# A change to a kernel

A Trainium2 kernel in raw Bass. Each change is traced through the code before it is run; then its result is given, and at the end why.

## The inputs

From the reference program:

~~~python
D_MODEL = 1024
BATCH = 1
SEQ = 256
DEPTH = 2
DEC_BATCH = 8
DEC_SEQ = 8
PAST_LEN = 2048
PAGE_SIZE = 128
N_EVEN = (DEPTH + 1) // 2
N_ODD = DEPTH // 2
RET_HEADS = 4
RET_DK = D_MODEL // 8
RET_DV = D_MODEL // 8
ML_HEADS = 4
ML_DK = D_MODEL // 8
ML_DV = D_MODEL // 8
ML_CONV = 4
HG_HEADS = 8
HG_DK = D_MODEL // 8
HG_DV = D_MODEL // 8
D_FF = 2816
N_EXPERTS = 8
TOP_K = 2
D_FF_EXPERT = 2816
RET_CHUNK = 128
ML_CHUNK = 128
HG_CHUNK = 16
ROPE_BASE = 10000.0
EPS = 1e-6
FORGET_BIAS_LO = 3.0
FORGET_BIAS_HI = 6.0
RET_W = RET_HEADS * RET_DV
ML_W = ML_HEADS * ML_DV
HG_W = HG_HEADS * HG_DV
AB_SPLITS = (RET_HEADS * RET_DK, RET_HEADS * RET_DK, RET_W, RET_W,
             ML_HEADS * ML_DK, ML_HEADS * ML_DK, ML_W, ML_W, ML_HEADS, ML_HEADS)
AB_IN = sum(AB_SPLITS)
C_SPLITS = (HG_HEADS * HG_DK, HG_HEADS * HG_DK, HG_W, HG_W)
C_IN = sum(C_SPLITS)
kernel_name = 'hybrid_retnet_mlstm_hgrn2_moe_step'
~~~

The reference program's inputs, by name, type and shape:

~~~text
x_prompt: float32 [1, 256, 1024]
x_sample: float32 [8, 8, 1024]
state_ret: float32 [1, 8, 4, 128, 128]
state_mlstm_c: float32 [1, 8, 4, 128, 128]
state_mlstm_n: float32 [1, 8, 4, 128]
state_mlstm_m: float32 [1, 8, 4]
state_conv: float32 [1, 8, 3, 1024]
state_hgrn: float32 [1, 8, 8, 128, 128]
ln_mix: float32 [2, 1024]
ln_ffn: float32 [2, 1024]
ln_final: float32 [1024]
w_in_ab: float32 [1, 1024, 4104]
b_gates_ab: float32 [1, 8]
conv_w_ab: float32 [1, 4, 1024]
conv_b_ab: float32 [1, 1024]
ret_gn: float32 [1, 512]
ml_gn: float32 [1, 512]
w_out_ab: float32 [1, 1024, 1024]
w_in_c: float32 [1, 1024, 4096]
hg_lower: float32 [2, 1024]
hg_gn: float32 [1, 1024]
w_out_c: float32 [1, 1024, 1024]
w_ffn_gate: float32 [1, 1024, 2816]
w_ffn_up: float32 [1, 1024, 2816]
w_ffn_down: float32 [1, 2816, 1024]
w_router: float32 [1, 1024, 8]
b_router: float32 [1, 8]
w_moe_gate: float32 [1, 8, 1024, 2816]
w_moe_up: float32 [1, 8, 1024, 2816]
w_moe_down: float32 [1, 8, 2816, 1024]
~~~

## The kernel

This version passes the check below. Parts that the changes do not touch are left out, as marked.

~~~python
import math
from contextlib import ExitStack
import numpy as np
import concourse.bass as bass
from concourse import mybir
F32 = mybir.dt.float32
I32 = mybir.dt.int32
F32R = mybir.dt.float32r
ALU = mybir.AluOpType
ACT = mybir.ActivationFunctionType
AX = mybir.AxisListType
P = 128
D = 1024
KD = D // P
TP = 256
NB, TS = 8, 8
SMP = NB * TS
NT = TP + SMP
# ... lines 19 to 21 left out
DH = 128
# ... lines 23 to 38 left out
CHW = [1024, 1024, 768]
NCH = 3
NUNIT = 35
SLOT_OF = [int(s) for s in "01230123012301230123012301230120312"]
# ... lines 43 to 48 left out
BIG = 1024.0
GAMMA = [1.0 - 2.0 ** (-5.0 - h) for h in range(H4)]
GROUP = {"rq": 0, "rk": 1, "rv": 2, "rg": 3, "mq": 4, "mk": 5, "mv": 6, "mo": 7}
AB_STEPS = [(w.rstrip("0123456789"), int("0" + w.lstrip("abcdefghijklmnopqrstuvwxyz_"))) for w in """
    rq gates rk rope0 rope1 columns rv score0 score1 mq0 mq1 along weigh0 mq2 along weigh1 conv0 center0 conv1
    silu0 mq3 state0 wh wl wh state1 conv2 wl score2 conv3 silu1 mk0 mk1 silu2 wh silu3 score3 weigh2 mk2
    along weigh3 silu4 wl state2 conv4 mv0 conv5 mk3 state3 conv6 wh silu5 shift4 wh mv1 wl silu6 mv2 mv3
    conv7 center1 silu7 wl mv4 score4 mv5 mo0 weigh4 wh shift5 mo1 state4 wl score5 wh center2 wl mo2
    finish4 weigh5 finish5 center3 center4 conv_out rg0 state5 center5 var0 root0 shift6 score6 mo3 weigh6
    mix0 mix1 wh mix2 gate0 wl rg1 shift7 finish6 score7 mix3 gate1 wh state6 mix4 mix5 wl center6 weigh7
    rg2 finish7 gate2 rg3 center7 gate3 h4 h5 state7 h0 h1 h2 h3
""".split()]
AB_HIGH = [u for name, u in AB_STEPS if name == "h"]
C_GROUP = {"f": 2, "q": 0, "g": 6}
C_STEPS = [(w.rstrip("0123456789"), int("0" + w.lstrip("abcdefghijklmnopqrstuvwxyz_"))) for w in """
    f0 wh wl wh ms f1 forget0 f2 wh f3 ln0 wl forget1 forget2 forget3 q0 q1 wh wl scan0 q2 q3 f4 xa0 da1 f5 xa1
    pa0 wh wl la0 da2 la1 pa1 xa2 wl da3 pa2 xa3 rt f6 la2 f7 wh pa3 da4 da5 xa4 la3 la4 xa5 pa4 forget4 wl da6
    q4 forget5 sig1 pa5 forget6 la5 q5 xa6 la6 wh pa6 forget7 ln1 da7 scan1 xa7 q6 q7 wl la7 pa7 silu1 end0
# ... lines 67 to 75 stand in the diff
for _name, _width in (("ident", P), ("ones", P), ("inv_d", P), ("eps", 1), ("pick", 16), ("center", P),
                      ("cos", NT), ("sin", NT), ("decay", H4 * 320), ("qdec", H4 * SMP), ("kdec", 3 * H4),
                      ("mmask", 192), ("reset", NT), ("minrow", NT), ("level", 7 * P),
                      ("bmask", NB), ("hmask", NB // 2), ("rowbase", 3 * NE), ("tri", P), ("tie", 64), ("slot", CAP)):
    CONST[_name] = (_at, _width)
    _at += _width
NCONST = _at
NFIRST = CONST["pick"][0]
PRM = {}
_at = 0
for _name, _rows in (("ln_mix", 16), ("ln_ffn", 16), ("conv_w", 32), ("conv_b", 8),
                     ("ret_gn", 4), ("ml_gn", 4), ("hg_lower", 16), ("hg_gn", 8)):
    PRM[_name] = _at
    _at += _rows
NPRM = _at
def constants():
    c = np.zeros((P, NCONST), np.float32)
    def put(name, value):
# ... lines 94 to 110 left out
    scale = DH ** -0.5
# ... lines 112 to 117 left out
    for h, g in enumerate(GAMMA):
        decay[:, h, :TP] = np.where(t >= s, g ** np.maximum(t - s, 0), 0) * scale
        decay[:SMP, h, TP:] = np.where(same, g ** np.maximum(t8 - s8, 0), 0) * scale
        qdec[:, h, :] = (g ** (np.arange(SMP) % TS + 1.0))[None, :] * scale
# ... lines 122 to 150 left out
def trunk_kernel(nc, A, O):
    with ExitStack() as ctx:
# ... lines 153 to 155 left out
        def S(name):
            if name not in sems:
                sems[name] = ctx.enter_context(nc.semaphore(name))
            return sems[name]
        banks = [ctx.enter_context(nc.psum_tensor(f"bank{i}", [P, 512], F32)) for i in range(8)]
        base = -(-nc.sbuf_base // 32) * 32
        RING = (DSTAGE + 2 * DSPLIT) * UNIT
        ring = sb("ring", [P, RING])
        hT = sb("hT", [P, KD, NT])
        arena = sb("arena", [P, 26880])
        AT_RING, AT_HT, AT_ARENA = 0, RING, RING + KD * NT
        def parts(name, at, *shape):
            assert at % 8 == 0
            return nc.alloc_sbuf_tensor_at(name, [P, *shape], F32R, offset=base + 4 * at)
# ... lines 170 to 210 left out
        HEADS = ((0, 1, 2, 3, 4, 5), (6, 7))
        SQH = {"hn0": [region(NT * u, NT) for u in range(KD)],
               "hn1": [region(5120 + NT * u, NT) for u in range(KD)]}
        ROT = region(13824, H4, NT)
        CUM = region(5120, KD, NT)
        LV = [[region(18176 + (2 * s + i) * 4 * NT, 4, NT) for i in range(2)] for s in range(2)]
        PH = region(23296, HG, 448)
        OH = region(0, KD, NT)
        XN = region(0, 3, D)
        PN = region(3072, P)
        CN = region(3200, D)
        NN = region(4224, P)
        CT = region(20256, KD, 27)
        CO = arena[0:27, 16480:16480 + D]
        CARRY = region(26672, KD, 24)
        FTH, FTL = parts("ff_hi", AT_ARENA, FT, NT), parts("ff_lo", AT_ARENA + FT * NT, FT, NT)
        NSG = 4
        SG = region(14080, NSG, NT)
        SQF = {"n1": region(0, KD, NT), "n2": region(20736, KD, NT), "n3": region(7680, KD, NT)}
# ... lines 230 to 235 stand in the diff
        XS, YS = region(4096, D), region(5120, D)
        AN, SL = region(6144, CH), region(7168, CH)
        AT_AT = {0: 0, 1: CH, 2: 0}
        ATH, ATL = parts("at_hi", AT_ARENA + 8192, 2 * CH), parts("at_lo", AT_ARENA + 8192 + 2 * CH, 2 * CH)
        XGH, XGL = parts("xg_hi", AT_HT, KD, CAP), parts("xg_lo", AT_HT + 1024, KD, CAP)
        STAGE = region(12544, NSTAGE, UNIT)
        SLOT_AT = [AT_RING + 2 * UNIT * i for i in range(NSPLIT - 1)] + [AT_ARENA]
        WH = [parts(f"w_hi_{i}", at, UNIT) for i, at in enumerate(SLOT_AT)]
        WL = [parts(f"w_lo_{i}", at + UNIT, UNIT) for i, at in enumerate(SLOT_AT)]
        FREE_TABLES = CONST["cos"][0]
        Y2 = cst[:, FREE_TABLES:FREE_TABLES + 3 * D].rearrange("p (i d) -> p i d", d=D)
        YN = Y2
        U_R = cst[:, FREE_TABLES:FREE_TABLES + KD * NT].rearrange("p (k n) -> p k n", n=NT)
        Y1, XA, GAIN = region(12544, 3, D), region(15616, 3, D), region(4096, D)
        part_units = lambda kind, c: [(kind, c, q) for q in range(CHW[c] // 256 if kind == "d" else KD // 2)]
        UNITS = [u for kind, c in (("g", 0), ("u", 0), ("g", 1), ("u", 1), ("d", 0), ("g", 2), ("u", 2), ("d", 1), ("d", 2))
                 for u in part_units(kind, c)]
# ... lines 253 to 262 left out
        def bank_columns(c):
            return [(g, slice(g * 512, min((g + 1) * 512, CHW[c]))) for g in range(2)]
# ... lines 265 to 313 left out
        WGH, WGL = parts("wgate_hi", AT_ARENA + 20472, KD, GROW), parts("wgate_lo", AT_ARENA + 20472 + KD * GROW, KD, GROW)
# ... lines 315 to 319 left out
        RTOK = sb("RTOK", [P, 3])
# ... lines 321 to 324 left out
        DWH = [parts(f"dense_hi_{i}", AT_RING + (DSTAGE + 2 * i) * UNIT, UNIT) for i in range(DSPLIT)]
        DWL = [parts(f"dense_lo_{i}", AT_RING + (DSTAGE + 2 * i + 1) * UNIT, UNIT) for i in range(DSPLIT)]
# ... lines 327 to 336 left out
        plan = [(kind, c, half) for kind, order in (("ab", AB_ORDER), ("oab", range(2)), ("ffn", range(NFC)),
                                                    ("fd", range(KD)), ("c", C_ORDER), ("oc", range(2)))
# ... lines 339 to 362 left out
        def after_fill(eng, name):
            kind, n = ticket[name]
            eng.wait_ge(filled[kind], n + 1)
        def after_empty(eng, name):
            kind, n = ticket[name]
            eng.wait_ge(emptied[kind], n + 1)
# ... lines 369 to 380 left out
        def _(pe):
# ... lines 382 to 514 left out
            def head_variances(tag, g):
                b = open_bank("act")
                for n, u in enumerate(HEADS[g]):
                    if tag == "hn0":
                        after_empty(pe, ("cen", u))
                    else:
                        pe.wait_ge(S("hn1_squares"), u + 1)
                    ins = mm(b[0:KD, 0:NT], C("pick")[:, KD - 1 - n:2 * KD - 1 - n], SQH[tag][u],
                             start=(n == 0), stop=(n == len(HEADS[g]) - 1))
                close_bank("act", ins, (tag, "var", g))
            def head_scale(tag, u):
                g = 0 if u in HEADS[0] else 1
                pe.wait_ge(S(tag + "_scales"), g + 1)
                b = open_bank("dve" if g == 0 else "act")
                ins = mm(b[:, 0:NT], spread_row(HEADS[g].index(u)), rows[:, g, :], start=True, stop=True)
                close_bank("dve" if g == 0 else "act", ins, (tag, "scale", u))
# ... lines 531 to 553 left out
            HA = (HH, HL_A)
# ... lines 555 to 604 left out
            def state_samples(layer, u):
# ... lines 606 to 608 left out
                for g in range(2):
                    b = open_bank("dve")
                    rows_g = slice(g * SMP // 2, (g + 1) * SMP // 2)
                    for h in range(2):
                        at = slice(2 * h, 2 * h + 2)
# ... lines 614 to 658 left out
            for n, (name, u) in enumerate(AB_STEPS):
# ... lines 660 to 700 left out
                elif name == "center":
                    center(u)
                elif name == "var":
                    head_variances("hn0", u)
                elif name == "mix":
                    head_scale("hn0", u)
                elif name == "conv_out":
                    conv_rows()
            head_variances("hn0", 1)
            def n_rows():
                pe.wait_ge(S("n_out"), 1)
                b = open_bank("act")
                ins = nc.tensor.transpose(b[0:36, 0:P], NOUT, ident)
                close_bank("act", ins, "n_out")
            def projection_out(kind, src, heads):
                out = {"oab": "mix0_h", "oc": "mix1_h"}[kind]
                order = [*AB_HIGH, *HEADS[1]] if kind == "oab" else range(KD)
# ... lines 718 to 728 stand in the diff
                                       n == 0, n == KD - 1)
                        if n == KD - 1:
                            close_bank("dve", ins, (kind, j))
                used_unit((kind, 0, 0), "dve", (kind, 1))
                for k in range(2, KD):
                    if k % 2 == 0:
                        w = need_unit(kind, k // 4, k % 4 // 2)
                    gemm_tile(w, k % 2 * P, src, "dve", (kind, k), KD)
                    if k % 2:
                        used_unit((kind, k // 4, k % 4 // 2), "dve", (kind, k))
            part.update(act="tail_act", dve="tail_dve")
            projection_out("oab", HA, "hn0")
            HF = (HH_F, HL_F)
            for f in range(FT):
                key = ("ffn", f // 2, f % 2)
                w = need_unit(*key)
                gemm_tile(w, 0, HF, "dve", ("fg", f), KD, "n1_h" if f == 0 else None)
# ... lines 746 to 764 left out
            HC = (HH, HL_C)
            def same_scores(s):
# ... lines 767 to 771 left out
                for h in range(4 * s, 4 * s + 4, 2):
                    b = open_bank("dve")
                    for j in range(2):
                        for i in range(2):
                            at = slice(i * P, (i + 1) * P)
# ... lines 777 to 784 left out
            def level_scores(s, j):
# ... lines 786 to 793 left out
                for h in range(0, 4, 2):
                    b = open_bank("dve")
                    for q in range(2):
                        for i in range(2):
                            at = slice(i * P, (i + 1) * P)
# ... lines 799 to 807 left out
            for n, (name, u) in enumerate(C_STEPS):
# ... lines 809 to 821 left out
                elif name == "varc":
                    head_variances("hn1", u)
                elif name == "mixc":
                    head_scale("hn1", u)
                elif name == "ms":
                    mean_squares("n2")
                elif name == "rt":
                    token_roots("n2")
                elif name == "v":
                    key = ("c", 4 + u // 6, u // 3 % 2)
                    token_block(need_unit(*key), HC, key, ("V", 1, u // 6), u % 3)
                elif name in ("la", "lb"):
                    if u == 0:
                        same_scores("ab".index(name[1]))
                    else:
                        level_scores("ab".index(name[1]), 8 - u)
                elif name == "turn":
                    pe.wait_ge(S("hgrn_kend"), u // 4 + 1)
                    turn_keys(1, u)
                elif name == "out":
                    after_empty(pe, (("V", 1, u // 4), u % 4 // 2, 2))
                    piece_along(outputs(1, u, PH[:, u, :], lambda: after_empty(pe, ("lv", u // 4, 0)), Q[:, u, TP:NT]))
                elif name == "state":
# ... lines 845 to 852 stand in the diff
                if k == 4:
                    mean_squares("n3")
                pe.wait_ge(S("n3_value"), k + 1)
                ins = mm(b[0:NE, 0:NT], wrt[:, k, :], U_R[:, k, :], start=(k == 0), stop=(k == KD - 1))
                if k < CREDIT:
                    ins.then_inc(S("unit_used"), 1)
            close_bank("dve", ins, "logit_rows")
            token_roots("n3")
            pe.wait_ge(S("logits_ready"), 1)
            b = open_bank("dve")
            for i, (t0, tn) in enumerate(BLK):
                ins = nc.tensor.transpose(b[0:tn, i * NE:(i + 1) * NE], LGT[:, t0:t0 + tn], ident[0:NE, 0:NE])
            close_bank("dve", ins, "logits")
            for i, (t0, tn) in enumerate(BLK):
                for g in range(2):
                    b = open_bank("act")
                    for k in range(4):
                        ins = nc.tensor.transpose(b[0:tn, k * P:(k + 1) * P], U_R[:, 4 * g + k, t0:t0 + tn], ident)
# ... lines 871 to 882 left out
            def spread():
                for g in range(2):
                    for m in range(4):
                        at = slice((4 * g + m) * P, (4 * g + m + 1) * P)
                        ins = nc.tensor.transpose(banks[g][:, m * CAP:(m + 1) * CAP], XS[:, at], ident)
                    ins.then_inc(S("xg_full"), 1)
            def first_block():
                pe.wait_ge(S("first_slots"), 3)
                for g in range(2):
                    for m in range(4):
                        at = slice((4 * g + m) * P, (4 * g + m + 1) * P)
                        for i, (t0, tn) in enumerate(BLK):
                            ins = mm(banks[2 + g][:, m * CAP:(m + 1) * CAP], HN[:, i, at], ONE[:, i, :],
# ... lines 896 to 907 left out
            def expert_round(it, last):
                def gate_or_up(kind, c, q):
# ... lines 910 to 917 left out
                    wh, wl = [w[SLOT_OF[p]][:, 0:unit_size(p)].rearrange("p (k n) -> p k n", n=CHW[c]) for w in (WH, WL)]
                    for j in range(2):
                        k = 2 * q + j
                        for g, at in bank_columns(c):
                            out = banks[(0 if kind == "g" else 2) + g][:, 0:at.stop - at.start]
                            ins = product3(out, (XGH[:, k, :], XGL[:, k, :]), (wh[:, j, at], wl[:, j, at]),
# ... lines 924 to 931 left out
                def down(c, r):
# ... lines 933 to 938 left out
                    wh, wl = [w[SLOT_OF[p]][:, :].rearrange("p (j n) -> p j n", n=D) for w in (WH, WL)]
                    for j in range(2):
                        ff = slice(AT_AT[c] + (2 * r + j) * P, AT_AT[c] + (2 * r + j + 1) * P)
                        for g in range(2):
                            at = slice(g * 512, (g + 1) * 512)
                            ins = product3(banks[4 + g][:, :], (ATH[:, ff], ATL[:, ff]), (wh[:, j, at], wl[:, j, at]),
# ... lines 945 to 976 left out
        def _(sp):
# ... lines 978 to 981 left out
            def load_dense(n):
# ... lines 983 to 987 left out
                if key == "ffn":
                    at = slice(c * FC + half * P, c * FC + half * P + P)
# ... lines 990 to 999 left out
                else:
                    at = slice(c * 512 + half * 256, c * 512 + (half + 1) * 256)
                    src = {"ab": w_ab, "oab": w_oab, "c": w_c, "oc": w_oc}[key][:, :, at]
# ... lines 1003 to 1044 left out
            after_fill(sp, ("oc", KD - 1))
# ... lines 1046 to 1072 left out
        def _(act):
# ... lines 1074 to 1079 left out
            def take(name):
                after_fill(act, name)
# ... lines 1082 to 1099 left out
            def split_dense():
# ... lines 1101 to 1106 left out
                fn(unit_flat(n, DWH), unit_flat(n, DST), ACT.Copy).then_inc(S("dense_hi"), 1)
            def high_of(tag, src, k, hi):
                act.wait_ge(S(tag + "_value"), k + 1)
                fn(hi[:, k, :], src[:, k, :], ACT.Copy).then_inc(S(tag + "_hi"), 1)
            def high(tag, src):
                for k in range(KD):
                    high_of(tag, src, k, HH)
# ... lines 1114 to 1130 left out
            fn(RS[:, :], RS[:, :], ACT.Sqrt, scale=1.0 / D, bias=C("eps")).then_inc(S("token_roots"), 1)
            free(fn(prm[:, :], take("prm")[:, 0:NPRM], ACT.Copy))
# ... lines 1133 to 1136 left out
            fn(CARRY.rearrange("p k n -> p (k n)"), b[:, 0:192], ACT.Copy)
            free(fn(NS0, b[:, 192:224], ACT.Copy))
# ... lines 1139 to 1141 left out
            fn(WGH[:, :, 0:H4], wgate[:, :, 0:H4], ACT.Copy)
            fn(WGH[:, :, 32:GROW], wgate[:, :, H4:2 * H4], ACT.Copy).then_inc(S("wgate_hi"), 1)
# ... lines 1144 to 1150 left out
            def conv_in(k):
# ... lines 1152 to 1156 left out
                fn(seqs[:, :, 0:3], CARRY[:, k, :].rearrange("p (b j) -> p b j", j=3), ACT.Copy)
                b = take(("ab", 4 + k // 4, k % 4))
                fn(row[:, 3:SX], b[:, 0:TP], ACT.Copy)
                free(fn(seqs[:, :, 3:3 + TS], b[:, TP:NT].rearrange("p (b t) -> p b t", t=TS), ACT.Copy))
            def gate_rows():
# ... lines 1162 to 1164 left out
                n = step(fn(Z_R, b[32:GROW, 0:NT], ACT.Copy))
# ... lines 1166 to 1169 left out
                n = step(fn(L_R, T_R, ACT.Exp, scale=-1.0))
# ... lines 1171 to 1175 left out
            def columns():
                b = take("cols")
                for i, (t0, tn) in enumerate(BLK):
                    ins = fn(SRC[0:tn, i].rearrange("p r h -> p (r h)"), b[0:tn, 8 * i:8 * i + 8], ACT.Copy)
                free(ins)
            def conv_rows():
                for g in range(2):
                    free(fn(CO[:, g * 512:(g + 1) * 512], take(("conv_out", g))[0:27, :], ACT.Copy))
# ... lines 1184 to 1191 left out
            def keys(layer, u, scale):
                b = take(("kn", layer, u))
                for i, (t0, tn) in enumerate(BLK):
                    dst, src = KN[0:tn, u % 2, i, :], b[0:tn, i * P:(i + 1) * P]
                    ins = fn(dst, src, ACT.Copy) if scale is None else fn(dst, src, ACT.Copy, scale=scale(i, tn))
                free(ins)
            def prompt_state(layer, u):
                b = take(("sp", layer, u))
                if u + 8 * layer >= 2:
                    act.wait_ge(S(f"sp_stored_{u % 2}"), 16 * ((u + 8 * layer) // 2))
                ins = fn(SPO[:, u % 2, :], b[:, 0:DH], ACT.Copy)
                if layer == 0 and u >= H4:
                    ins = fn(NRAW[:, u - H4, :], b[:, DH:DH + 9], ACT.Copy)
                free(ins)
                out = O["hg_p"] if layer else O["ret_p"] if u < H4 else O["mc_p"]
                after_empty(act, ("sp", layer, u))
                act.dma_start(out[0, 0, u if layer else u % H4], SPO[:, u % 2, :]).then_inc(S(f"sp_stored_{u % 2}"), 16)
            kdec = C("kdec").rearrange("p (i h) -> p i h", h=H4)
# ... lines 1210 to 1216 stand in the diff
                free(fn(SQH["hn0"][u], b[:, 0:NT], ACT.Square))
            def shift(u):
                b = take(("em", u))
                if u >= H4 + 2:
                    after_empty(act, ("den", u - 2))
                free(fn(EM[:, u % 2, :], b[:, 0:NT], ACT.Exp, scale=-1.0))
                after_empty(act, ("bc", u))
                h = u - H4
                fn(WB[:, 0:TP], WB[:, 0:TP], ACT.Exp, bias=SRC[:, 0, 0, h:h + 1])
                fn(WB[:, TP:384], WB[:, TP:384], ACT.Exp, bias=SRC[:, 1, 0, h:h + 1])
                fn(WB[0:SMP, 384:448], WB[0:SMP, 384:448], ACT.Exp,
                   bias=SRC[0:SMP, 2, 0, h:h + 1]).then_inc(S("w_exp"), 1)
            for name, u in AB_STEPS:
                if name in ("rq", "rk"):
                    split_dense()
                    for h in range(4):
                        if h == 3:
                            split_dense()
                        free(fn((Q, K)[GROUP[name]][:, h, :], take(("ab", GROUP[name], h))[:, 0:NT], ACT.Copy))
# ... lines 1236 to 1245 left out
                elif name == "wh":
# ... lines 1247 to 1255 left out
                elif name == "score":
                    if u >= 2:
                        after_fill(act, ("ss", 0, u - 2, 1))
# ... lines 1259 to 1266 left out
                elif name == "root":
                    head_roots("hn0", u)
                elif name == "conv_out":
                    conv_rows()
                elif name == "h":
                    after_fill(act, ("ab", 3, 3))
                    if u < H4:
                        act.wait_ge(S("gated0"), u + 1)
                    else:
                        after_empty(act, ("hn0", "scale", u))
                    mixed_high("mix0", OR, u)
            def projected_out(kind, tag, src=None, hi=None):
                for u in range(4):
                    if u < 3:
                        split_dense()
                    for k in (2 * u, 2 * u + 1):
                        squares(tag, lambda k: after_empty(act, (kind, k)), (k,))
                        if hi is not None:
                            high_of(tag, src, k, hi)
                split_dense()
            head_roots("hn0", 1)
            for u in HEADS[1]:
                after_empty(act, ("hn0", "scale", u))
                mixed_high("mix0", OR, u)
            split_dense()
            free(fn(NTO[:, :], take("n_out")[0:36, 0:P], ACT.Copy))
# ... lines 1293 to 1297 left out
            projected_out("oab", "n1", U_F, HH_F)
            root("n1")
            for f in range(FT + 1):
                if f > 0:
                    after_empty(act, ("fu", f - 1))
                    fn(FTH[:, f - 1, :], SG[:, (f - 1) % NSG, :], ACT.Copy).then_inc(S("ff_hi"), 1)
# ... lines 1304 to 1307 left out
            for k in range(KD):
# ... lines 1309 to 1312 left out
                high_of("n2", U_C, k, HH)
            split_dense()
            root("n2")
            def level_exps(s, j):
                act.wait_ge(S(f"level_diff{s}"), 8 - j)
                L = LV[s][j % 2]
                cols = slice(0, TP) if j >= 3 else slice(0, NT)
                fn(L[:, :, cols], L[:, :, cols], ACT.Exp).then_inc(S(f"level_exp{s}"), 1)
            for name, u in C_STEPS:
                if name in ("f", "q") and u < 4:
                    after_empty(act, ("c", name, u))
                    if name == "f":
                        fn(K[:, u, :], K[:, u, :], ACT.Sigmoid).then_inc(S("f_sigmoid"), 1)
                    else:
                        fn(Q[:, u, :], Q[:, u, :], ACT.Silu).then_inc(S("q_silu"), 1)
                elif name == "rt":
                    b = take(("n2", "rt"))
                    fn(RTOK[:, 0:2], b[:, 0:2], ACT.Copy)
                    free(fn(RTOK[0:SMP, 2:3], b[0:SMP, 2:3], ACT.Copy))
                elif name == "wh":
                    split_dense()
                elif name == "sig":
                    after_empty(act, ("c", "f", 7))
                    fn(K[:, 4:8, :], K[:, 4:8, :], ACT.Sigmoid).then_inc(S("f_sigmoid"), 1)
                elif name == "ln":
                    act.wait_ge(S("hgrn_k"), 4 * u + 4)
                    fn(LV[u][1][:, :, :], LV[u][1][:, :, :], ACT.Ln).then_inc(S("forget_ln"), 1)
                elif name == "silu":
# ... lines 1341 to 1348 stand in the diff
                elif name == "xend":
                    act.wait_ge(S("end_diff"), u + 1)
                    at = slice(4 * u, 4 * u + 4)
                    fn(LV[u][1][:, :, :], LV[u][1][:, :, :], ACT.Exp).then_inc(S("end_exp"), 1)
                    fn(ES[:, at, :], CUM[:, at, TP:NT], ACT.Exp).then_inc(S("end_exp"), 1)
                elif name == "turn":
                    if u >= 2:
                        after_fill(act, ("ss", 1, u - 2, 1))
                    keys(1, u, None)
                elif name == "out":
                    free(fn(OH[:, u, :], take(("num", 1, u))[:, 0:NT], ACT.Copy))
                elif name == "sq":
                    after_empty(act, ("num", 1, u))
# ... lines 1362 to 1375 stand in the diff
            fn(RTOK[:, 0:2], b[:, 0:2], ACT.Copy)
            free(fn(RTOK[0:SMP, 2:3], b[0:SMP, 2:3], ACT.Copy))
            after_empty(act, ("n3", "rt"))
            for i, (t0, tn) in enumerate(BLK):
                for g in range(2):
                    free(fn(HN[0:tn, i, g * 512:(g + 1) * 512], take(("hn", i, g))[0:tn, :], ACT.Copy,
                            scale=RTOK[0:tn, i:i + 1]))
            act.wait_ge(S("router_diff"), 1)
            fn(GATE[:, :, :], GATE[:, :, :], ACT.Exp).then_inc(S("router_exp"), 1)
            def split_high(done, p, k):
                s = STAGE_OF[p]
                act.wait_ge(stage_landed[s], k * (32 * stage_uses[s]) + 32 * (STAGE_OF[:p].count(s) + 1))
                act.wait_ge(S("unit_used"), done + (p - distance(SLOT_OF, p) + 1 + CREDIT))
                fn(WH[SLOT_OF[p]][:, 0:unit_size(p)], STAGE[:, s, 0:unit_size(p)], ACT.Copy).then_inc(S("unit_hi"), 1)
            def tokens_high(k, g, first):
                act.wait_ge(S("xg_full"), k + g + 1)
                hi = XGH[:, 4 * g:4 * g + 4, :].rearrange("p k n -> p (k n)")
                fn(hi, banks[first + g][:, :], ACT.Copy).then_inc(S("xg_high"), 1)
# ... lines 1394 to 1403 left out
            def expert_round(it, last):
# ... lines 1405 to 1413 left out
                def turned(c):
                    act.wait_ge(S("t_full"), it * NCH + c + 1)
                    for g, at in bank_columns(c):
                        ins = fn(ATH[:, AT_AT[c] + at.start:AT_AT[c] + at.stop], banks[6 + g][:, 0:at.stop - at.start], ACT.Copy)
                    ins.then_inc(S("at_hi"), 1)
                for p in range(NU):
# ... lines 1420 to 1426 left out
                    if p == NU - 1 and last:
# ... lines 1428 to 1430 left out
                        fn(YS[:, 0:512], banks[4][:, :], ACT.Copy).then_inc(S("last_rows"), 1)
                    elif p == NU - 1:
                        act.wait_ge(S("unit_used"), it * NU + CREDIT + NU)
                        act.wait_ge(S("rows_written"), it * 16 + 16 * (NZERO + 1))
                        for g in range(2):
                            ins = fn(YS[:, g * 512:(g + 1) * 512], banks[4 + g][:, :], ACT.Copy)
# ... lines 1437 to 1450 left out
            for i, (t0, tn) in enumerate(BLK):
# ... lines 1452 to 1454 left out
                fn(SS[0:tn, i:i + 1], SS[0:tn, i:i + 1], ACT.Sqrt, scale=1.0 / D, bias=C("eps", tn)).then_inc(
# ... lines 1456 to 1460 left out
        def _(dve):
# ... lines 1462 to 1468 left out
            def take(name):
                after_fill(dve, name)
                kind, n = ticket[name]
                assert kind in ("dve", "tail_dve") or "scale" in name
# ... lines 1473 to 1477 left out
            pad_values()
            v.memset(PB[SMP:P, :, 384:448], 0.0)
            v.memset(rows[:, :, :], 0.0).then_inc(S("rows_zero"), 1)
            v.memset(wprow[:, :], 0.0).then_inc(S("rows_zero"), 1)
            def free(ins):
                ins.then_inc(emptied[held["kind"]], 1)
            split = iter(range(NDENSE))
            def split_dense():
                n = next(split, None)
                if n is None:
                    return
                dve.wait_ge(S("dense_hi"), n + 1)
                v.tensor_tensor(unit_flat(n, DWL), unit_flat(n, DST), unit_flat(n, DWH).bitcast(F32),
                                ALU.subtract).then_inc(S("dense_split"), 1)
            def low(tag, k, src, lo, hi=HH):
                dve.wait_ge(S(tag + "_hi"), k + 1)
                v.tensor_tensor(lo[:, k, :], src[:, k, :], hi[:, k, :].bitcast(F32), ALU.subtract).then_inc(
# ... lines 1495 to 1501 stand in the diff
                v.tensor_scalar(dst[:, k, :], xT[:, k, :], prow(gain, row + k), None, ALU.mult).then_inc(
                    S(tag + "_value"), 1)
            def add_squares(tag, k):
                total = SQF[tag][:, 0, :]
                before = {"n1": 0, "n2": KD - 1, "n3": 2 * (KD - 1)}[tag]
                dve.wait_ge(S(tag + "_squares"), k + 1)
                if k > 1:
                    dve.wait_ge(S("squares_summed"), before + k - 1)
                v.tensor_tensor(total, total, SQF[tag][:, k, :], ALU.add).then_inc(S("squares_summed"), 1)
            def scale_of(tag):
                after_empty(dve, (tag, "ms"))
                v.reciprocal(rsq[:, :], rsq[:, :]).then_inc(S(tag + "_scale"), 1)
                dve.wait_ge(S(tag + "_scale"), 1)
            def add_to_x(name, k):
                b = take(name)
                free(v.tensor_tensor(xT[:, k, :], xT[:, k, :], b[:, 0:NT], ALU.add))
            v.memset(RS[:, :], 1.0).then_inc(S("scales_one"), 1)
# ... lines 1519 to 1526 left out
            scale = take("n0_scale")
            for k in range(KD + 1):
                if k < KD:
                    ins = v.scalar_tensor_tensor(out=OR[:, k, :], in0=xT[:, k, :], scalar=prow("ln_mix", k),
                                                 in1=scale[:, 0:NT], op0=ALU.mult, op1=ALU.mult)
# ... lines 1532 to 1541 left out
            def gate_rows():
# ... lines 1543 to 1549 left out
                step(v.scalar_tensor_tensor(out=Z_R, in0=Z_R, scalar=0.0, in1=L_R, op0=ALU.min, op1=ALU.subtract))
                step(v.tensor_tensor_scan(B_R, C("reset", H4), Z_R, 0.0, ALU.mult, ALU.add))
                step(v.tensor_tensor(SRC_R, I_R, B_R, ALU.subtract))
# ... lines 1553 to 1589 left out
            def new_states(layer, u, scale):
                slot = ST[:, u % NST]
                dve.wait_ge(S(f"state_in_{layer}_{u % NST}"), 16 * (u // NST + 1))
                for g in range(2):
                    b = take(("ss", layer, u, g))
                    for s in range(4):
                        q = 4 * g + s
                        ins = v.scalar_tensor_tensor(out=slot[:, q, :], in0=slot[:, q, :], scalar=scale(q),
# ... lines 1598 to 1649 left out
            def head_reciprocals(tag, g):
                after_empty(dve, (tag, "var", g))
                v.reciprocal(HS[:, g, :], HS[:, g, :]).then_inc(S(tag + "_scales"), 1)
            def scaled_head(src, tag, u):
                b = take((tag, "scale", u))
                if tag == "hn0" and u >= H4:
                    free(v.scalar_tensor_tensor(out=src[:, u, :], in0=b[:, 0:NT], scalar=prow("ml_gn", u - H4),
                                                in1=src[:, u, :], op0=ALU.mult, op1=ALU.mult))
                else:
                    free(v.tensor_tensor(src[:, u, :], src[:, u, :], b[:, 0:NT], ALU.mult))
# ... lines 1660 to 1668 left out
            for name, u in AB_STEPS:
                if name == "rq":
                    split_dense()
                    dve.wait_ge(S("wgate_hi"), 1)
                    for at, of in ((slice(0, H4), slice(0, H4)), (slice(32, GROW), slice(H4, 2 * H4))):
                        ins = v.tensor_tensor(WGL[:, :, at], wgate[:, :, of], WGH[:, :, at].bitcast(F32), ALU.subtract)
# ... lines 1675 to 1683 left out
                elif name == "wl":
# ... lines 1685 to 1697 left out
                elif name == "score":
                    if u >= 2:
                        after_fill(dve, ("num" if u < H4 + 2 else "den", *((0,) if u < H4 + 2 else ()), u - 2))
# ... lines 1701 to 1713 left out
                elif name == "root":
                    head_reciprocals("hn0", u)
                elif name == "mix":
                    after_empty(dve, ("cen", u))
                    scaled_head(OR, "hn0", u)
                elif name == "gate":
                    after_empty(dve, ("hn0", "scale", u))
# ... lines 1721 to 1723 left out
                elif name == "h":
                    mixed_low("mix0", OR, u, HL_A, AB_HIGH.index(u))
            def projected_out(kind, tag, row, dst, lo=None, hi=None):
                for k in range(KD):
# ... lines 1728 to 1730 left out
                    if k > 0 and lo is not None:
                        low(tag, k - 1, dst, lo, hi)
# ... lines 1733 to 1736 left out
                if lo is not None:
                    low(tag, KD - 1, dst, lo, hi)
# ... lines 1739 to 1743 left out
            v.tensor_tensor(LBT[:, 0, :], bound[:, 0, :], LBT[:, 2, :], ALU.subtract)
            v.tensor_tensor(LBT[:, 1, :], bound[:, 1, :], LBT[:, 2, :], ALU.subtract).then_inc(S("lb_max"), 1)
            head_reciprocals("hn0", 1)
            for u in HEADS[1]:
                after_empty(dve, ("cen", u))
                scaled_head(OR, "hn0", u)
                mixed_low("mix0", OR, u, HL_A, u)
# ... lines 1751 to 1757 left out
            projected_out("oab", "n1", 0, U_F, HL_F, HH_F)
            for f in range(FT + 1):
# ... lines 1760 to 1766 left out
                if f > 0:
                    dve.wait_ge(S("ff_hi"), f)
                    v.tensor_tensor(FTL[:, f - 1, :], SG[:, (f - 1) % NSG, :], FTH[:, f - 1, :].bitcast(F32),
                                    ALU.subtract).then_inc(S("ff_ready"), 1)
# ... lines 1771 to 1802 left out
            def level_differences(s, j):
                ls, lt, _ = halves(LV[s][j % 2], j)
                cs, ct, ref = of_half(CUM, s, j)
                v.tensor_tensor(lt, ct, ref.to_broadcast(list(ct.shape)), ALU.subtract)
                v.tensor_tensor(ls, ref.to_broadcast(list(cs.shape)), cs, ALU.subtract).then_inc(S(f"level_diff{s}"), 1)
# ... lines 1808 to 1843 left out
            for name, u in C_STEPS:
                if name in C_GROUP:
                    b = take(("c", name, u))
                    if name == "g" and u < 4:
                        after_fill(dve, ("lv", 0, 0))
                    dst = {"f": K, "q": Q, "g": GC}[name]
                    free(v.tensor_tensor(dst[:, u, :], b[:, 0:NT], rsq[:, :], ALU.mult))
                elif name == "wl":
# ... lines 1852 to 1872 left out
                elif name in ("da", "db"):
                    s = "ab".index(name[1])
                    if u > 1:
                        after_fill(dve, ("lv", s, 9 - u))
# ... lines 1877 to 1883 left out
                elif name == "end":
                    at = slice(4 * u, 4 * u + 4)
                    end = LV[u][1]
                    after_fill(dve, ("lv", u, 1))
                    v.tensor_tensor(end[:, :, 0:TP], CUM[:, at, TP - 1:TP].to_broadcast([P, 4, TP]), CUM[:, at, 0:TP],
                                    ALU.subtract)
                    cs = CUM[:, at, TP:NT].rearrange("p h (b t) -> p h b t", t=TS)
                    v.tensor_tensor(end[:, :, TP:NT].rearrange("p h (b t) -> p h b t", t=TS),
                                    cs[:, :, :, TS - 1:TS].to_broadcast([P, 4, NB, TS]), cs,
                                    ALU.subtract).then_inc(S("end_diff"), 1)
                elif name == "kend":
                    at = slice(4 * u, 4 * u + 4)
                    dve.wait_ge(S("end_exp"), 2 * u + 2)
                    v.tensor_tensor(K[:, at, :], K[:, at, :], LV[u][1][:, :, :], ALU.mult).then_inc(S("hgrn_kend"), 1)
                    v.tensor_tensor(Q[:, at, TP:NT], Q[:, at, TP:NT], ES[:, at, :], ALU.mult).then_inc(S("qe1"), 1)
                elif name == "state":
                    dec = ES[:, u, :].rearrange("p (b t) -> p b t", t=TS)[:, :, TS - 1]
                    new_states(1, u, lambda q: dec[:, q:q + 1])
                elif name == "rootc":
                    head_reciprocals("hn1", u)
# ... lines 1904 to 1925 stand in the diff
            after_empty(dve, "logit_rows")
            v.tensor_scalar(LGT, LGT, brt[:, 0:1], None, ALU.add).then_inc(S("logits_ready"), 1)
            step(v.memset(LG[:, :, :], 0.0))
            b = take("logits")
            v.tensor_copy(LG[:, 0:2, :], b[:, 0:16].rearrange("p (i e) -> p i e", e=NE))
            free(v.tensor_copy(LG[0:SMP, 2, :], b[0:SMP, 16:24]))
            after_empty(dve, "logits")
            c1 = CMP[:, :, :].rearrange("p i (e f) -> p (i e) f", f=NE)
            c2 = CM2[:, :, :].rearrange("p i (e f) -> p (i e) f", f=NE)
            for i in range(3):
                other = LG[:, i, :].unsqueeze(1).to_broadcast([P, NE, NE])
                me = LG[:, i, :].unsqueeze(2).to_broadcast([P, NE, NE])
                v.tensor_tensor(c1[:, i * NE:(i + 1) * NE, :], other, me, ALU.is_gt)
                v.tensor_tensor(c2[:, i * NE:(i + 1) * NE, :], other, me, ALU.is_equal)
            v.reduce_max(V1[:, :], LG[:, :, :], AX.X)
            step(v.memset(RND[:, :], 0.0))
            step(v.tensor_tensor(CM2[:, :, :], CM2[:, :, :], C("tie").unsqueeze(1).to_broadcast([P, 3, 64]), ALU.mult))
            step(v.tensor_tensor(CMP[:, :, :], CMP[:, :, :], CM2[:, :, :], ALU.add))
            step(v.tensor_reduce(SELM[:, :, :].rearrange("p i e -> p (i e)"), c1, AX.X, ALU.add))
            v.tensor_scalar(SELM[:, :, :], SELM[:, :, :], 1.5, None, ALU.is_lt).then_inc(S("chosen"), 1)
            v.tensor_tensor(GATE[:, :, :], LG[:, :, :], V1[:, :].unsqueeze(2).to_broadcast([P, 3, NE]),
                            ALU.subtract).then_inc(S("router_diff"), 1)
# ... lines 1948 to 1969 left out
            step(v.tensor_tensor(ROW_OF[:, 1, :], ROW_OF[:, 1, :], ROW_OF[:, 0, :], ALU.subtract))
# ... lines 1971 to 1976 left out
            def split_low(hi, p):
                s, w = STAGE_OF[p], SLOT_OF[p]
                dve.wait_ge(S("unit_hi"), hi)
                n = unit_size(p)
                v.tensor_tensor(WL[w][:, 0:n], STAGE[:, s, 0:n], WH[w][:, 0:n].bitcast(F32), ALU.subtract).then_inc(
                    S("unit_split"), 1)
            def tokens_low(k, g, first):
                dve.wait_ge(S("xg_high"), k + g + 1)
                hi, lo = [X[:, 4 * g:4 * g + 4, :].rearrange("p k n -> p (k n)") for X in (XGH, XGL)]
                v.tensor_tensor(lo, banks[first + g][:, :], hi.bitcast(F32), ALU.subtract).then_inc(S("xg_low"), 1)
# ... lines 1987 to 2013 left out
            def expert_round(it, last):
# ... lines 2015 to 2022 left out
                def turned(c):
                    dve.wait_ge(S("at_hi"), it * NCH + c + 1)
                    for g, at in bank_columns(c):
                        to = slice(AT_AT[c] + at.start, AT_AT[c] + at.stop)
                        ins = v.tensor_tensor(ATL[:, to], banks[6 + g][:, 0:at.stop - at.start], ATH[:, to].bitcast(F32),
                                              ALU.subtract)
# ... lines 2029 to 2066 left out
            for i, (t0, tn) in enumerate(BLK):
                dve.wait_ge(S("x_rows"), i + 1)
                dve.wait_ge(S("half_sum"), i + 4)
                for g in range(2):
                    at = slice(g * 512, (g + 1) * 512)
# ... lines 2072 to 2079 left out
        def _(pool):
# ... lines 2081 to 2100 left out
            def spread(layer, u):
                if u >= 1:
                    after_fill(pool, ("ss", layer, u - 1, 1))
# ... lines 2104 to 2142 left out
            after_fill(pool, ("fd", KD - 1))
# ... lines 2144 to 2159 left out
            for i, (t0, tn) in enumerate(BLK):
                after_empty(pool, ("hn", i, 1))
                for j in range(2):
                    row = bass.IndirectOffsetOnAxis(ap=IDX[0:tn, j, i:i + 1], axis=0)
                    g.indirect_dma_start(XD[:, :], row, HN[0:tn, i, :], None).then_inc(S("rows_sent"), 16)
# ... lines 2165 to 2196 left out
~~~

## The check

Each version is built for the chip and then run in the instruction-level simulator with its race detector on. The run must end, and the outputs must be finite and agree with the reference within bounds. A version can fail by a data race, a semaphore race, a deadlock, NaN or inf, wrong values, a read of memory that it has not written, or a refusal by the build. The simulator fills memory that was never written with NaN and refuses most reads of bytes that still belong to an earlier tile.

## Change 1, to the kernel above

~~~diff
--- before.py
+++ after.py
@@ -67,9 +67,9 @@
     xend0 kend0 v0 xb0 v1 pb0 wh db1 wh xb1 wl lb0 turn0 lb1 v2 la8 v3 db2 pb1 v4 wl wh xb2 wl out0 v5 v6 pb2
     lb2 db3 state0 turn1 v7 xb3 lb3 sq0 v8 wh pb3 out1 wl v9 turn2 db4 out2 sq1 db5 xb4 lb4 state1 v10 state2
     pb4 db6 xb5 g0 lb5 turn3 sq2 xb6 wh v11 pb5 out3 wh wl pb6 sq3 lb6 wl g1 db7 xb7 g2 pb7 g3 lb7 end1 state3
-    xend1 wh g4 lb8 kend1 g5 wh wl turn4 turn5 silug0 out4 wl sq4 gate0 out5 sq5 varc0 rootc0 state4 g6 gate1
-    gate2 mixc0 g7 gate3 state5 turn6 turn7 out6 mixc1 mixc2 mixc3 out7 state6 wl sq6 gate4 gate5 mixc4 sq7
-    gate6 mixc5 wh silug1 gate7 state7
+    xend1 wh g4 lb8 kend1 wh wl g5 turn4 turn5 silug0 out4 sq4 gate0 out5 sq5 wl gate1 state4 varc0 rootc0
+    turn6 gate2 gate3 state5 turn7 g6 out6 sq6 silug1 mixc0 mixc1 mixc2 mixc3 h0 h1 h2 h3 out7 sq7 gate4 gate5
+    mixc4 mixc5 h4 h5 varc1 rootc1 g7 state6 silug2 gate6 gate7 mixc6 h6 mixc7 h7 wh wl state7
 """.split()]
 CONST = {}
 _at = 0
@@ -230,6 +230,7 @@
         HH = parts("h_hi", AT_HT, KD, NT)
         HL_A, HL_C, HL_O = parts("h_lo_a", AT_ARENA + 22064, KD, NT), parts("h_lo_c", AT_ARENA + 15616, KD, NT), \
             parts("h_lo_o", AT_ARENA + 20736, KD, NT)
+        HH_O = parts("h_hi_o", AT_ARENA + 5120, KD, NT)
         HH_F, HL_F = parts("h_hi_f", AT_ARENA + 15360, KD, NT), parts("h_lo_f", AT_ARENA + 17920, KD, NT)
         U_F, U_C = region(17920, KD, NT), region(15616, KD, NT)
         HN = region(4096, 3, D)
@@ -718,11 +719,10 @@
                 w = need_unit(kind, 0, 0)
                 b = [open_bank("dve", j) for j in range(2)]
                 for n, k in enumerate(order):
-                    if k == HEADS[1][0]:
+                    if kind == "oab" and k == HEADS[1][0]:
                         for u in HEADS[1]:
                             head_scale(heads, u)
-                        if kind == "oab":
-                            n_rows()
+                        n_rows()
                     pe.wait_ge(S(out), n + 1)
                     for j in range(2):
                         ins = product3(b[j][:, 0:NT], [x[:, k, j * P:(j + 1) * P] for x in w], [x[:, k, :] for x in src],
@@ -845,8 +845,7 @@
                     after_empty(pe, (("V", 1, u // 4), u % 4 // 2, 2))
                     state_prompt(1, u)
                     piece_along(state_samples(1, u))
-            head_variances("hn1", 1)
-            projection_out("oc", (HH, HL_O), "hn1")
+            projection_out("oc", (HH_O, HL_O), "hn1")
             pe.wait_ge(S("router_in"), 32)
             b = open_bank("dve")
             for k in range(KD):
@@ -1210,7 +1209,8 @@
             def head_roots(tag, g):
                 free(fn(HS[:, g, :], take((tag, "var", g))[0:KD, 0:NT], ACT.Sqrt, bias=C("eps", KD)))
             def mixed_high(out, src, u):
-                fn(HH[:, u, :], src[:, u, :], ACT.Copy).then_inc(S(out + "_hi"), 1)
+                hi = {"mix0": HH, "mix1": HH_O}[out]
+                fn(hi[:, u, :], src[:, u, :], ACT.Copy).then_inc(S(out + "_hi"), 1)
             def centered(u):
                 b = take(("cen", u))
                 fn(OR[:, u, :], b[:, 0:NT], ACT.Copy)
@@ -1341,8 +1341,8 @@
                     after_empty(act, ("c", "q", 7))
                     fn(Q[:, 4:8, :], Q[:, 4:8, :], ACT.Silu).then_inc(S("q_silu"), 1)
                 elif name == "silug":
-                    after_empty(act, ("c", "g", 4 * u + 3))
-                    at = slice(4 * u, 4 * u + 4)
+                    at = (slice(0, 4), slice(4, 6), slice(6, 8))[u]
+                    after_empty(act, ("c", "g", at.stop - 1))
                     fn(GC[:, at, :], GC[:, at, :], ACT.Silu).then_inc(S("g_silu"), 1)
                 elif name in ("xa", "xb"):
                     level_exps("ab".index(name[1]), 7 - u)
@@ -1362,14 +1362,12 @@
                     fn(SQH["hn1"][u], OH[:, u, :], ACT.Square).then_inc(S("hn1_squares"), 1)
                 elif name == "rootc":
                     head_roots("hn1", u)
+                elif name == "h":
+                    after_fill(act, ("hn1", "var", 0 if u in HEADS[0] else 1))
+                    after_empty(act, ("hn1", "scale", u))
+                    mixed_high("mix1", OH, u)
                 elif name == "state":
                     prompt_state(1, u)
-            after_fill(act, ("c", "g", 7))
-            for u in range(KD):
-                if u == 2:
-                    head_roots("hn1", 1)
-                after_empty(act, ("hn1", "scale", u))
-                mixed_high("mix1", OH, u)
             projected_out("oc", "n3")
             root("n3")
             b = take(("n3", "rt"))
@@ -1495,7 +1493,8 @@
                     S(tag + "_h"), 1)
             def mixed_low(out, src, u, lo, place):
                 dve.wait_ge(S(out + "_hi"), place + 1)
-                v.tensor_tensor(lo[:, u, :], src[:, u, :], HH[:, u, :].bitcast(F32), ALU.subtract).then_inc(
+                hi = {"mix0": HH, "mix1": HH_O}[out]
+                v.tensor_tensor(lo[:, u, :], src[:, u, :], hi[:, u, :].bitcast(F32), ALU.subtract).then_inc(
                     S(out + "_h"), 1)
             def gained(tag, row, k, dst):
                 gain = "ln_mix" if tag == "n2" else "ln_ffn"
@@ -1904,22 +1903,17 @@
                 elif name == "mixc":
                     dve.wait_ge(S("gated1"), u + 1)
                     scaled_head(OH, "hn1", u)
+                elif name == "h":
+                    mixed_low("mix1", OH, u, HL_O, u)
                 elif name == "gate":
                     dve.wait_ge(S("hn1_squares"), u + 1)
-                    dve.wait_ge(S("g_silu"), u // 4 + 1)
+                    dve.wait_ge(S("g_silu"), (1, 1, 1, 1, 2, 2, 3, 3)[u])
                     v.scalar_tensor_tensor(out=OH[:, u, :], in0=OH[:, u, :], scalar=prow("hg_gn", u), in1=GC[:, u, :],
                                            op0=ALU.mult, op1=ALU.mult).then_inc(S("gated1"), 1)
             after_fill(dve, ("lv", 1, 0))
-            for u in range(KD):
-                if u == 2:
-                    head_reciprocals("hn1", 1)
-                if u in HEADS[1]:
-                    dve.wait_ge(S("gated1"), u + 1)
-                    scaled_head(OH, "hn1", u)
-                mixed_low("mix1", OH, u, HL_O, u)
-            v.memset(HN[SMP:P, 2, :], 0.0)
             v.memset(ONE[SMP:P, 2, :], 0.0)
             projected_out("oc", "n3", 8, U_R)
+            v.memset(HN[SMP:P, 2, :], 0.0)
             b = take("logit_rows")
             dve.wait_ge(S("router_in"), 32)
             free(v.tensor_tensor(LGT, b[0:NE, 0:NT], rsq[0:NE, :], ALU.mult))
~~~

### Trace

1. Hunks in order.
 - `C_STEPS` tail: `g5` after a `wh wl`, `g6`/`g7` moved, gates reordered, `h0..h7`, `varc1`, `rootc1`, `mixc6`, `mixc7`, `silug2` added.
 - `HH_O`: F32R, arena 5120, `KD*NT` = 2560 words.
 - `projection_out`: the scale matmuls and `n_rows` now run for "oab" only.
 - After the PE loop: `head_variances("hn1", 1)` removed; "oc" reads `HH_O`.
 - `mixed_high`, `mixed_low`: high buffer chosen by tag.
 - `silug`: slices 0:4, 4:6, 6:8, one `g_silu` increment each.
 - ACT: `h` branch added, trailing loop and its `("c","g",7)` wait removed.
 - DVE: `h` branch, `gate` thresholds (1,1,1,1,2,2,3,3), trailing loop removed, `HN` memset moved after `projected_out("oc")`.

2. Token counts. Old tail: `wh` 3, `wl` 3. New tail: `wh` before `g4`, one after `kend1`, one after `h7`; `wl` after `kend1`, after `sq5`, after `h7`. Again 3 and 3. Every one of `g4..g7`, `turn4..7`, `out4..7`, `sq4..7`, `gate0..7`, `mixc0..7`, `h0..7`, `state4..7`, `varc0/1`, `rootc0/1` appears once. `silug` occurs for 0, 1, 2, matching the three slices.

3. Can the splits starve a gemm? Counting through the list, 13 `wl` precede `g4`; those in the tail are 14, 15 and 16. The g units are dense C units 12 to 15, two heads each. The old DVE list took `g4` and `g5` before `wl` 14, so at least two units were split before the loop, or the old list would have blocked. Then `wl` 14 covers unit 15 at the latest, and it stands ahead of `g6`. DVE now meets `wl` 14 before taking `g5`; it needs `wh` 14, which ACT issues before `g4`. If `wh` 14 waits for a used unit, with two split slots that is unit 13, finished at `g3`. `wh` 15 could wait for `g5` on PE, and `g5` needs only `wl` 13. `wh` 16 could wait for `g7`, which is earlier on PE and whose banks DVE takes before its own `wl` 16. All `wl` still lie before `state7`, and 15 before `state4`, as before relative to the states. No cycle.

4. Who owns arena 5120 to 7680? Among others, `CUM` (same range), `SQH["hn1"][u]` at 5120+320u, then `HH_O[:, u, :]` at exactly the same bytes, and `HN` at 4096..7168. Could `h0` overwrite squares PE still reads? ACT does `after_fill(act, ("hn1", "var", 0 ...))`; that matmul group reads heads 0..5 and fills only when it stops. Heads 6, 7 use var 1, closed before `h6`. `CUM`: `sq u` has already overwritten the same bytes; the last seen readers are DVE `end1` and ACT's `ES` exponent in `xend1`, both before `sq4`. Closed.

5. `HL_O` is 20736..23296, exactly `LV[1][0]` (20736..22016) and `LV[1][1]` (22016..23296). The wait `after_fill(dve, ("lv", 1, 0))` now stands after the `h` writes. Is `h0` racing PE's read of `LV[1][0]` in `lb8`? `level_scores` uses `open_bank("dve")`. PE closes those banks before `g5` and `g6`, also dve banks; DVE takes `("c","g",5)` with a higher ticket of the same filled counter before `h0`. That take implies level 0 has finished. `LV[1][1]` was read by PE at level 1, awaited in `end1`, and by DVE's own `kend1`. Buffers still live for `state6`, `state7` and `out7` were live beside `LV[1]` in the earlier heads, so they do not share those bytes (`PH` begins at 23296; `ES` is written while `LV[1][1]` is live). Closed for PE's reads.

6. `g7` now follows `h0..h5`. It reads `HH` (hT) and `HL_C` (15616..18176). The high writes go to `HH_O`, the low ones to 20736 and above. Neither touches them, so the removed `("c","g",7)` wait has nothing left to guard.

7. Gates. `gate0` needs `hn1_squares` 1 and `g_silu` 1: `sq4` and `silug0` precede it. `gate4` needs 2: `silug1` waits for the emptied `g5` and precedes. `gate6` needs 3: `silug2` waits for `g7` emptied, and DVE takes `g7` before `gate6`. `varc0` needs squares 6, and `sq5` precedes; `varc1` needs 8, and `sq7` precedes. `mixc6` needs `gated1` 7 and PE needs `hn1_scales` 2 from `rootc1`. All are met in list order.

8. The `emptied["tail_act"]` counter has two writers: scale banks 6 and 7 are opened as "act" but DVE frees them. The tail tickets are var 1, sp 6, scale 6, scale 7, sp 7. Can DVE free scale 6 before ACT frees sp 6, letting a wait be met by the wrong increment? In `prompt_state` ACT itself waits `after_empty(act, ("sp", layer, u))` before its store. Only afterwards does it run `silug2`, giving `g_silu` 3; DVE's `gate6` waits for that and precedes `mixc6`. So the sp 6 free comes first. DVE frees 6 then 7 in FIFO order. ACT's `h7` waits for scale 7 emptied before `state7` frees sp 7. The order is unique. The Trainium skill states that ScalarE and VectorE queues are strict FIFO, and here waits enforce the cross-engine part.

9. ACT/DVE ping-pong at `h0`: DVE waits `mix1_hi` 1; ACT `h0` waits scale 0 emptied, done by DVE's `mixc0`, earlier. ACT must first pass `out6`, `sq6`, `silug1`; PE issues `out6` before `mixc0`. `piece_along` is left out. If it deferred `out6` into `g7` this would block, but the old list had `out5 sq5 varc0` with `g6` only later, where PE's own `varc0` needs `sq5`; deferral would have hung there. Same at `h4`: `out7`, `sq7` precede.

10. Counts: ACT writes h in order 0..7, DVE passes `place` = u and waits `mix1_hi` u+1, PE waits `mix1_h` n+1 over `range(KD)`. `mixed_low` reads `HH_O` for "mix1", the same bytes ACT wrote.

11. `HN[SMP:P, 2, :]` is 6144..7168, inside `HH_O`. Placed after `projected_out("oc")`, which adds each `("oc", k)` bank, so PE has finished reading `HH_O`. ACT's HN writes wait on later `("hn", ...)` banks. `ONE` is left zeroed before "oc", now after DVE took the ss banks of `state7`; its address is left out.

12. `turn6` before `state5`: `KN[:, 0]` was last read by state 4, and ACT waits `("ss", 1, 4, 1)`. `turn7` waits for state 5, which precedes it. `parts` asserts `at % 8`: 5120 keeps the alignment of the other arena parts, and no new space is taken.

13. Forecast: a pass. The riskiest new access is DVE's write of `HL_O` over `LV[1]` ahead of the old `lv` wait, closed for PE's reads by the take of `("c","g",5)`. Next is the shared `emptied["tail_act"]`, closed by `after_empty(act, ("sp", layer, u))` followed by `silug2`. What remains open is the left-out PE weaving code and the pool loop.

Verdict before the run: it passes the check (chance of passing: 80 in 100).

### Result

The version passed the check.

## Why change 1 passed

A near version failed with a data race:

~~~text
RaceCondition: Single-core race (core 0)
WRITE(arena) without proper synchronization with prior op READ(h_hi_o_55) which is PE instruction #4135, but this WRITE is only synchronized with PE instructions through #4105.
Prior Instruction I-4901 :  PE Matmult out=[dt.float32@bank4_set:[[512, 128], [1, 320]]] in=[dt.float32r@h_hi_o_55_set+1280:[[2560, 128], [1, 320]], dt.float32r@dense_lo_0_74_set+1152:[[2048, 128], [1, 128]]] start_tensor_calc=False stop_tensor_calc=False tile_size=(128, 128) tile_position=(0, 0) 
Current Instruction I-10202 : DVE Memset wait:S[filled_for_tail_dve]>=143 out=[dt.float32@arena_set+1726464:[[26880, 64], [1, 1024]]] mode=Const constant=0 
~~~

From that version to this one:

~~~diff
--- before.py
+++ after.py
@@ -1912,7 +1912,7 @@
                                            op0=ALU.mult, op1=ALU.mult).then_inc(S("gated1"), 1)
             after_fill(dve, ("lv", 1, 0))
-            v.memset(HN[SMP:P, 2, :], 0.0)
             v.memset(ONE[SMP:P, 2, :], 0.0)
             projected_out("oc", "n3", 8, U_R)
+            v.memset(HN[SMP:P, 2, :], 0.0)
             b = take("logit_rows")
             dve.wait_ge(S("router_in"), 32)
~~~

The easiest place to break is the zero fill of `HN[SMP:P, 2, :]`. `HN = region(4096, 3, D)`, so its third block is arena 6144 to 7168. The change puts `HH_O` at arena 5120 to 7680, so the fill covers parts of heads 3 and 6 and all of heads 4 and 5. PE reads those heads in `projection_out("oc", (HH_O, HL_O), "hn1")`.

The near version filled before `projected_out("oc", "n3", 8, U_R)`. Its message pairs that memset (offset 1726464 = 64 × 26880 + 6144) with a PE read of `h_hi_o` at +1280, which is 4 × 320, head 4. DVE was ordered only after PE instruction #4105, and the read is #4135. The code shows the overlap, and the message supplies the missing order.

This version runs the memset after `projected_out`. By then DVE has likely taken every ("oc", k) bank (its loop is partly left out), and each bank fills only after PE's reads for it. Before the change "oc" read `HH`, at `AT_HT`, so the early fill did not touch it.

PE's reads of `LV[1]` are ordered before the `HL_O` writes by DVE's earlier take of ("c", "g", 5).

On a chip. No chip run of this version is shown, and a pass in the simulator leaves that open.

The trace in hindsight. The forecast was right. Step 11 decided it: it placed the fill at 6144 to 7168 inside `HH_O` and named the "oc" takes that order it. The near run confirms that this order is needed. Step 13 ranked the `HL_O` write over `LV[1]` as the riskiest access, while the only failure shown is at the memset.

Step 3 rested on a guess about two split slots and on left-out splitting code. Step 9 argued from the old list about the unseen `piece_along`. Step 11 used the partly omitted `projected_out`. The pass settles these for this build in the simulator, along with step 13's doubt about the weaving code and the pool loop.

To carry over. When an operand buffer is moved into shared memory, list every other view over its new bytes, small padding memsets included, and check that each later write comes after a wait or an explicit drain that covers the last read of the moved buffer.
